# A change to a kernel

A Trainium2 kernel in raw Bass. Each change is traced through the code before it is run; then its result is given, and at the end why.

## The inputs

From the reference program:

~~~python
D_MODEL = 1024
BATCH = 1
SEQ = 512
DEPTH = 1
N_MEM = 256
EPS = 1e-6
GLA_HEADS = 4
GLA_DK = D_MODEL // (2 * GLA_HEADS)
GLA_DV = D_MODEL // GLA_HEADS
GLA_RANK = 16
GLA_GATE_NORM = 16.0
GLA_CHUNK = 64
DSA_HEADS = 8
DSA_KV_HEADS = 2
DSA_HD = D_MODEL // DSA_HEADS
IDX_HEADS = 8
IDX_DIM = 64
TOPK_MAX = 256
Q_BLOCK = 128
REL_BUCKETS = 32
REL_MAX_DIST = 128
X_HEADS = 4
X_HD = D_MODEL // X_HEADS
N_BRANCH = 3
SPLIT_SIZES = (
    GLA_HEADS * GLA_DK,
    GLA_HEADS * GLA_DK,
    GLA_HEADS * GLA_DV,
    GLA_RANK,
    GLA_HEADS * GLA_DV,
    DSA_HEADS * DSA_HD,
    DSA_KV_HEADS * DSA_HD,
    DSA_KV_HEADS * DSA_HD,
    IDX_HEADS * IDX_DIM,
    IDX_DIM,
    IDX_HEADS,
    DSA_HEADS * DSA_HD,
    X_HEADS * X_HD,
    X_HEADS * X_HD,
    N_BRANCH * D_MODEL,
)
W_IN_COLS = 11352
DEPTH_2 = 2
N_A_LAYERS = DEPTH_2 // 2
N_B_LAYERS = DEPTH_2 - N_A_LAYERS
HEAD_DIM = 64
ROPE_THETA = 10000.0
MLSTM_HEADS = 4
MLSTM_DQK = MLSTM_DV // 2
MLSTM_CHUNK = 64
def setup_inputs(seed=0):
    out = dict(first_inputs(seed))
    for name, value in second_inputs(seed + 1).items():
        if name != "x":
            out[name + "_2"] = value
    return out
def setup_inputs(seed=0):
    import zlib
    import numpy as np
    out = dict(_drawn_inputs(seed))
    spreads = {}
    factors = {'g_mem': 5.444,
     'g_mem_2': 3.64,
     'sinks_b_2': 27.334,
     'b_gla_a': 3.147,
     'g_gla': 2.872,
     'g_mlstm_out_2': 3.06,
     'g_kv_2': 8.0}
    for name, (base, spread) in spreads.items():
        noise = np.random.default_rng([zlib.crc32(name.encode()), seed]).standard_normal(out[name].shape)
        drawn = base * np.exp(spread * noise) if base else spread * noise
        out[name] = __import__('jax').numpy.asarray(drawn.astype(out[name].dtype))
    for name, factor in factors.items():
        out[name] = (out[name] * factor).astype(out[name].dtype)
    return out
~~~

## The kernel

This version passes the check below. Parts that the changes do not touch are left out, as marked.

~~~python
import math
from contextlib import ExitStack
import numpy as np
import concourse.bass as bass
from concourse import mybir
F32 = mybir.dt.float32
F32R = mybir.dt.float32r
I32 = mybir.dt.int32
U32 = mybir.dt.uint32
ALU = mybir.AluOpType
ACT = mybir.ActivationFunctionType
AX = mybir.AxisListType
P = 128
# ... lines 14 to 52 left out
def swa_columns():
    order = []
    for block in range(SW_H // 2):
        for half in range(2):
            order.append(6 * (block // 3) + 3 * half + block % 3)
    return order
SWA_ORDER = swa_columns()
def swa_blocks(half):
    return [(t, b) for t in (2 * half, 2 * half + 1) for b in range(0 if t else 1, 2)]
# ... lines 62 to 97 left out
            run("w_in_a", 768, 768)
            full("w_in_a", 2312)
            run("w_in_a", 1536, 768)
        else:
            full("w_kv", 0)
            for c in range(3):
                out.append([("w_in_b", 0, KT, 64 * SWA_ORDER[4 * c + i], 64, 64 * i) for i in range(4)])
                if c == 1:
                    full("w_kv", 256)
            full("w_in_b", 768)
            run("w_mem_kv_1", 0, 2 * C)
        run(f"w_out_{layer}", 0, 1024)
        for c in range(FF // C):
            full(f"w_ffn_in_{layer}", C * c)
            full(f"w_ffn_in_{layer}", FF + C * c)
        for c in range(4):
            for r0, rt in FFN_ROWS:
                full(f"w_ffn_out_{layer}", C * c, r0=r0, rt=rt)
    return out
NS = len(slots())
def first_slot(weight):
    return next(s for s, pieces in enumerate(slots()) if pieces[0][0] == weight)
def slot_width(s):
    return {0: P, first_slot("w_in_a"): GATES}.get(s, C)
PAIRS = FF // C
FIRST, LAST = 2, 2 * PAIRS - 1
PRODUCTS = ([(name, i) for i in range(FIRST, LAST + 1) for name in ("P1", "P2", "P5", "P6", "P4-", "P3-", "P7")]
            + [("P4", LAST), ("P3", LAST)])
DONE = {}
for _name, _i in PRODUCTS:
    if not _name.endswith("-") or _i > FIRST:
# ... lines 129 to 146 stand in the diff
          "act_first": PAIRS - 1, "act_second": PAIRS - 1, "act_hi": PAIRS, "act_lo": PAIRS, "half_hi": 1}
def whole(s):
    return s // 2 - SEVEN // 2 * sum(s >= first_slot(f"w_ffn_in_{layer}") + 2 * PAIRS for layer in range(2))
def value_pieces(c):
    out = []
    for h in range(ML_H):
        a, b = max(C * c, ML_DV * h), min(C * (c + 1), ML_DV * (h + 1))
        if a < b:
            out.append((h, a - ML_DV * h, b - ML_DV * h, a - C * c))
    return out
class Waits:
    def __init__(self, eng, chain):
        self.eng, self.chain, self.at, self.links = eng, chain, {}, 0
    def next(self, sem, by=1):
        self.at[sem.name] = self.at.get(sem.name, 0) + by
        self.eng.wait_ge(sem, self.at[sem.name])
    def link(self, instruction):
        self.links += 1
        instruction.then_inc(self.chain, 1)
        self.eng.wait_ge(self.chain, self.links)
def build(nc, stream, x_in, mem_in, mem2_in, consts, cols, gposts, wup, gmlb, pos_in, line, out):
    ctx = ExitStack()
    with ctx:
        def sb(name, shape, dt=F32):
            return ctx.enter_context(nc.sbuf_tensor(name, shape, dt))
        def region(name, kbytes):
            base = ctx.enter_context(ExitStack())
            def place(tensor, at, shape, dt=F32):
                with ExitStack() as inner:
                    if at:
                        inner.enter_context(nc.sbuf_tensor(f"before_{tensor}", [P, int(at * 256)], F32))
                    return inner.enter_context(nc.sbuf_tensor(tensor, shape, dt))
# ... lines 179 to 181 left out
        raw = sb("raw", [P, 2, KT, C])
# ... lines 183 to 188 left out
        place, close = region("H", 32)
# ... lines 190 to 202 left out
        place, close = region("XR", 16)
# ... lines 204 to 212 left out
        place, close = region("R", 99)
# ... lines 214 to 271 left out
        mo0 = place("mo0", 60, [P, 2, T])
        xpm = place("xpm", 32, [P, 2, NT, M])
        xptm = place("xptm", 40, [P, 2, 2, T])
        yahi = place("yahi", 16, [P, KT, T], F32R)
        yalo = place("yalo", 0, [P, KT, T], F32R)
        ljunk = place("ljunk", 16, [P, ML_DV])
        mk0 = place("mk0", 80, [P, 2, M])
        mv0 = place("mv0", 82, [P, 2, M])
        bhi = place("bhi", 0, [P, KT, T], F32R)
        blo = place("blo", 16, [P, KT, T], F32R)
        sk = place("sk", 32, [P, NT, C])
        sv = place("sv", 36, [P, NT, C])
        sq = place("sq", 40, [P, 3, NT, C])
        qrT = place("qrT", 40, [P, 6, T])
        mqb = place("mqb", 52, [P, 2, T])
        ra = place("ra", 56, [P, NT, C])
        rb = place("rb", 89, [P, NT, C])
        slg0 = place("slg0", 93, [P, 2, 2, C])
        memxb = place("memxb", 70, [P, 2, D])
        memjb = place("memjb", 62, [P, 1, D])
        slg_first = place("slg_first", 66, [P, 2, 2, C])
        so = place("so", 62, [P, 6, T])
        skr = place("skr", 81, [P, NT, C])
        krT = place("krT", 85, [P, 2, T])
        sqra = place("sqra", 32, [P, NT, C])
        xpt1 = [place("xpt1a", 32, [P, 2, T]), place("xpt1b", 81, [P, 2, T])]
        cs = place("cs", 97, [P, 2, NT, 32])
        a32 = place("a32", 0, [P, FFT, T])
        alo = place("alo", 0, [P, FFT, T], F32R)
        ahi = place("ahi", 44, [P, FFT, T], F32R)
        left32 = place("left32", 8, [P, 4, 4, C])
# ... lines 303 to 308 stand in the diff
        PS = ctx.enter_context(nc.psum_tensor("PS", [P, 8, 512], F32))
        hi_places, lo_places = (b_[:, :, :, :].rearrange("p s k c -> p (s k c)").rearrange("p (o k c) -> p o k c", o=8, k=4)
                                for b_ in (whi, wlo))
        def operand_place(name, i, a):
# ... lines 313 to 323 stand in the diff
        gate_act = gated_[:, 0:4, C:T]
        def corner(i, at_):
            if i % 2 == 0:
                return gate_act[:, at_, :]
            return a32[:, i - 1 + at_ // 2, at_ % 2 * C:at_ % 2 * C + C]
        def act_corners(q):
            return a32[:, 2 * q:2 * q + 2, :].rearrange("p j (h t) -> p (j h) t", h=2)
        low = slice(IDX_D, BIAS_ROW + 1)
        ident = K[:, K_ID:K_ID + P]
        u64 = K[:, K_U64:K_U64 + P]
        u128 = K[:, K_U128:K_U128 + P]
        ones = K[:, K_ONE:K_ONE + P]
        swa = K[:, K_SWA:K_SWA + C]
        dcm = K[:, K_DCM:K_DCM + P]
        lcm = K[:, K_LCM:K_LCM + P]
        hot = K[0:BUCKETS, K_HOT:K_HOT + 384]
        inv = K[:, K_INV:K_INV + 32]
        relb_v = V[0:BUCKETS, V_ALL:V_COLS]
        epsv = V[:, V_EPS:V_EPS + 1]
        ss = small[:, 0:16]
        root = small[:, 16:32]
        rstd = small[:, 32:48]
        iwt = small[:, 48:80].rearrange("p (t h) -> p t h", t=NT)
        nmax = small[:, 80:88].rearrange("p (b t) -> p b t", b=2)
        psum_ = small[:, 340:348].rearrange("p (b t) -> p b t", b=2)
        prec = small[:, 360:368].rearrange("p (b t) -> p b t", b=2)
        top8 = small[:, 96:104]
        dec = small[:, 104:136].rearrange("p (h c) -> p h c", h=GLA_H)
        lgt = small[:, 136:168].rearrange("p (t g) -> p t g", t=NT)
        lex = small[:, 184:200].rearrange("p (t h) -> p t h", t=NT)
        lgf = small[:, 200:216].rearrange("p (t h) -> p t h", t=NT)
# ... lines 355 to 375 left out
        S = {}
# ... lines 377 to 397 left out
        for name in COUNTS:
            sem(name)
        def reached(eng, layer):
            def wait(name, count):
                eng.wait_ge(S[name], COUNTS[name] * layer + count)
# ... lines 403 to 405 left out
        def _(pe):
# ... lines 407 to 417 left out
            def gemm_features(hi, lo, groups=(0, P), rows=P, tokens=T, arrival=None, between=None, beside=None):
# ... lines 419 to 421 left out
                for g, c in enumerate(groups):
                    for i, k in enumerate(row_order(m) if arrival is normed else range(KT)):
# ... lines 424 to 433 left out
            def gemm_tokens(hi, lo, width=C, tiles=NT, arrival=None, between=None, beside=None):
# ... lines 435 to 441 left out
                for t in range(tiles):
# ... lines 443 to 445 left out
                    for i, k in enumerate(row_order(m) if arrival is normed_twice else range(KT)):
# ... lines 447 to 470 left out
            def project(hi, lo, first, arrival, parts=(range(4), range(4, KT)), between=None):
                nonlocal n
                for c in range(3):
# ... lines 474 to 480 left out
                    for ks in parts if c == 0 else (range(KT),):
                        if begun == 4 and between:
                            between()
                        for t in range(NT):
                            for i, k in enumerate(ks):
# ... lines 486 to 504 left out
            def turn_normed(src, ready, first=1):
                stored()
                tiles = src.shape[1]
                for t in range(tiles):
                    halved = t == NT - 1
                    w.next(S["xn_half"] if halved else ready)
                    for i, k in enumerate(row_order(m)):
# ... lines 512 to 523 left out
            def cross_head(h, query):
# ... lines 525 to 541 left out
                def values():
                    w.next(S["pt_ready"])
                    for v in range(2):
                        for j in range(2):
                            last = nc.tensor.matmul(PS[:, 6 + v, :], mv[:, j, h * X_HD + v * P:h * X_HD + v * P + P],
                                                    xpt[:, h % 2, j, :], start=(j == 0), stop=(j == 1))
                    last.then_inc(S["pv_psum"], 1)
                return logits, turn, values
            def index_scores(qt, half):
                for h in range(4 * half, 4 * half + 4):
                    if qt > 1 or half:
# ... lines 553 to 695 left out
            def values(u):
                kv, qt = u // NT // 2, u % NT
                w.next(S["pt_ready"])
                if u == 0:
                    pe.wait_ge(pair_free[value_slot % 2], value_slot // 2 + 1)
                for i in range(2):
                    for b in range(qt + 1):
                        last = nc.tensor.matmul(PS[:, 6, i * P:i * P + P], dv[:, b, kv * P:kv * P + P], pt[:, i, b, :],
                                                start=(b == 0), stop=(b == qt))
                last.then_inc(S["pv_psum"], 1)
            def units(first):
                def at(g, late):
                    u = first + g
                    if late:
                        values(u)
# ... lines 711 to 765 left out
            def feed_forward(layer):
# ... lines 767 to 772 left out
                n0, a, free_a, free_b = n, n % 2, m // 2 + 1, (m + 1) // 2 + 1
                bank_a, bank_b = 2 * (m % 2), 2 * ((m + 1) % 2)
                for up in range(2):
# ... lines 776 to 781 left out
                    for j in range(2):
                        for at_, k in enumerate(order):
# ... lines 784 to 793 left out
                def product(i, left, right, bank, begins, ends):
                    o = operand_place(right, i, a)
                    reach("operand_lo", MADE[right, i])
                    for k in range(4):
                        lw, ll = hi_places[:, o, k, :], lo_places[:, o, k, :]
                        rh, rl = (half[:, k, :] for half in left)
# ... lines 800 to 802 left out
                    last.then_inc(S["product_done"], 1)
# ... lines 804 to 811 left out
                def first_block(i):
# ... lines 813 to 816 left out
                    product(i, block(0, 0), "B11", x1(i), True, False)
                def second_block(i):
# ... lines 819 to 822 left out
                    product(i, block(1, 0), "B21", 4, True, True)
                def fifth(i):
# ... lines 825 to 830 left out
                    product(i, left_sum(1), "T1", x3(i), True, False)
                def sixth(i):
# ... lines 833 to 835 left out
                    product(i, left_sum(2), "T2", x1(i), False, False)
                def fourth(i):
                    reach("u3_copied", i - FIRST + 1)
                    product(i, block(1, 1), "T4", x1(i), False, True)
                def third(i):
# ... lines 841 to 843 left out
                    product(i, left_sum(4), "B22", x3(i), False, True)
                def seventh(i):
# ... lines 846 to 848 left out
                    product(i, left_sum(3), "T3", x1(i), False, False)
                for i in range(FIRST, LAST + 1):
# ... lines 851 to 858 left out
                n = n0 + 2 * PAIRS
                def end():
                    fourth(LAST)
                    third(LAST)
# ... lines 863 to 936 left out
            def beside_second_keys(g, late):
# ... lines 938 to 940 left out
                elif (g, late) == (0, 1):
# ... lines 942 to 956 left out
            def heads_step(h, step):
# ... lines 958 to 961 left out
                elif step == 1:
                    w.next(S["lb_ready"])
                    scores(0)
                elif step == 3 and h:
                    w.next(S["hm_ready"])
                    scores(h)
            def beside_first_gate(t):
# ... lines 969 to 973 left out
                elif t == 3:
                    w.next(S["mp_exp"])
                    head_logits(1)
            def beside_second_gate(t):
# ... lines 978 to 980 left out
                elif t == 1:
                    w.next(S["mp_exp"])
                    head_logits(2)
                elif t == 2:
# ... lines 985 to 990 left out
            def beside_third_gate(t):
# ... lines 992 to 994 left out
                elif t == 1:
                    w.next(S["mo_copied"])
                    head_turn(2)
                elif t == 2:
# ... lines 999 to 1018 left out
            def turned_split(k):
                if k == 2:
                    w.next(S["y_lo"], 2)
                elif k in (4, 5, 6):
# ... lines 1023 to 1045 left out
            def logits(u):
                pair_, half = u // 2, u % 2
                if u:
                    w.next(S["lg_ready"])
                for t in (2 * half, 2 * half + 1):
# ... lines 1051 to 1056 left out
            def turn(u):
# ... lines 1058 to 1060 left out
                for i in range(2):
                    for j, (t, b) in enumerate(swa_blocks(u % 2)):
                        last = nc.tensor.transpose(PS[:, 6 + i, j * P:j * P + P], slg[u][:, i, t % 2, b * P:b * P + P], ident)
                last.then_inc(S["p_turned"], 1)
            def values(u):
                w.next(S["pt_ready"])
                if u == 0:
                    pe.wait_ge(pair_free[value_slot % 2], value_slot // 2 + 1)
                for j, (t, b) in enumerate(swa_blocks(u % 2)):
                    for i in range(2):
                        h = SWA_ORDER[2 * (u // 2) + i]
                        ro, kv = slice(SW_HD * (h % 2), SW_HD * (h % 2) + SW_HD), h // 3
                        last = nc.tensor.matmul(PS[ro, 6, (t % 2) * P:(t % 2) * P + P], sv[:, t + b - 1, kv * SW_HD:(kv + 1) * SW_HD],
                                                spt[:, i, j, :], start=(b == 0 or t == 0), stop=(b == 1))
                last.then_inc(S["pv_psum"], 1)
# ... lines 1076 to 1102 left out
            def beside_second_queries(site):
                if site == 5:
                    turn_rotated(sqra)
                elif site == 7:
                    w.next(S["rot_copied"], 2)
                    logits(0)
            def beside_values(site):
                if site == 1:
                    logits(1)
                elif site == 6:
                    turn(0)
            def beside_third_queries(site):
                if site == 0:
                    logits(2)
                elif site == 1:
                    values(0)
                    turn_rotated(skr)
                elif site == 2:
# ... lines 1121 to 1124 left out
                elif site == 3:
                    values(1)
                elif site == 4:
                    logits(4)
                    turn(2)
                elif site == 5:
                    w.next(S["hlo_ready"], 4)
                    turn_memory_half(4)
                    values(2)
                elif site == 7:
                    turn(3)
                    logits(5)
            def beside_memory_queries(site):
                if site == 0:
                    values(3)
                elif site == 1:
                    turn(4)
                elif site == 2:
                    logits(6)
                    values(4)
                    turn_rotated(sqra)
                elif site == 3:
                    logits(7)
                    turn(5)
                elif site == 5:
                    values(5)
                    w.next(S["rot_copied"], 2)
                    logits(8)
                elif site == 6:
                    turn(6)
            def beside_memory_keys(site):
                if site == 0:
                    values(6)
                    logits(9)
                elif site == 2:
                    turn(7)
                elif site == 6:
                    values(7)
                elif site == 7:
                    logits(10)
            def beside_memory_values(site):
                if site == 0:
                    turn(8)
                elif site == 2:
                    values(8)
# ... lines 1170 to 1182 left out
            values(9)
# ... lines 1184 to 1186 left out
            values(10)
# ... lines 1188 to 1195 left out
            values(11)
# ... lines 1197 to 1207 left out
        def _(act):
            w = Waits(act, S["act_chain"])
            n = m = 0
            def copy(out_, in_, scale=1.0, func=ACT.Copy):
                return nc.scalar.activation(out_, in_, func, scale=scale)
            def split(s):
                if s < NS:
# ... lines 1215 to 1218 left out
                    copy(whi[:, s % 2, :, cols_], raw[:, s % 2, :, cols_])\
# ... lines 1220 to 1350 left out
            def index_relu(qt, half):
                for h in range(4 * half, 4 * half + 4):
                    if qt > 1 or half:
# ... lines 1354 to 1449 left out
            for u in range(4 * NT):
# ... lines 1451 to 1453 left out
                elif u in (2, 6, 10):
                    store_features(dq, (u + 2) // 4, DSA_HD ** -0.5, splits=False)
                elif u % 2 == 0:
# ... lines 1457 to 1473 left out
            for h in range(X_H):
                if h + 1 < X_H:
                    store_features(xq, h + 1, X_HD ** -0.5)
                else:
                    z_store()
                cross_turned(h)
                if h + 1 < X_H:
                    cross_exps(h + 1)
                cross_output(h)
            w.next(S["o_copied"], X_H)
            output_upper(xo, 0)
            for c in range(1, 4):
                z_store()
                output_upper(xo, c)
            merge(last=True)
            project(junk1, 4, lambda: memory_roots(memxa, memja, 2))
            def feed_forward(gain, layer, more=True):
                nonlocal n, m
                reach = reached(act, layer)
                n0, a, free_b = n, n % 2, (m + 1) // 2 + 1
                bank_a, bank_b = 2 * (m % 2), 2 * ((m + 1) % 2)
                upper(gain, hhi)
                split(n + 1)
                act.wait_ge(S["hlo_ready"], LOWER[layer])
                for k in range(4, KT):
                    last = copy(h32[:, k, :], PS[:, k, :], V[:, gain + k:gain + k + 1])
                last.then_inc(S["left_kept"], 1)
                computed()
                copy(a32[:, 0:2, :], pair(), func=ACT.Silu).then_inc(pair_free[m % 2], 1)
                n, m = n + 2, m + 2
# ... lines 1504 to 1528 stand in the diff
                operand("T3", FIRST)
                def copy_p1(i):
                    reach("product_done", DONE["P1", i])
                    if i > FIRST:
                        reach("c11_added", i - FIRST)
                    copy(p1_copy, PS[:, bank_a + i % 2, 0:C]).then_inc(S["p1_copied"], 1)
                def copy_u2(i):
                    reach("product_done", DONE["P6", i])
                    if i >= FIRST + 2:
                        reach("c12_added", i - 1 - FIRST)
                    copy(u2_copy[i % 2], PS[:, bank_a + i % 2, 0:C]).then_inc(S["u2_copied"], 1)
                def copy_u3(i):
                    reach("product_done", DONE["P7", i])
                    if i > FIRST:
                        reach("c22_added", i - FIRST)
                    copy(u3_copy, PS[:, bank_a + i % 2, 0:C]).then_inc(S["u3_copied"], 1)
                def take_c21(i):
                    q = i // 2
                    reach("product_done", DONE["P4", i])
                    if i % 2 == 0 and q > 1:
                        reach("act_second", q - 1)
                    copy(corner(i, 1), PS[:, bank_a + i % 2, 0:C], func=ACT.Copy if i % 2 else ACT.Silu)\
                        .then_inc(S["c21_taken"], 1)
                def silu_first(i):
                    reach("c11_added", i - FIRST + 1)
                    reach("c22_added", i - FIRST + 1)
                    copy(gate_act[:, 0::3, :], gate_act[:, 0::3, :], func=ACT.Silu).then_inc(S["silu_first"], 1)
                def silu_second(i):
                    reach("c12_added", i - FIRST + 1)
                    copy(gate_act[:, 2, :], gate_act[:, 2, :], func=ACT.Silu).then_inc(S["silu_second"], 1)
                def upper_act(q):
                    if q:
                        reach("act_first", q)
                        reach("act_second", q)
                    else:
                        act.wait_ge(pair_free[bank_b // 2], free_b)
                    copy(ahi[:, 2 * q:2 * q + 2, :], a32[:, 2 * q:2 * q + 2, :]).then_inc(S["act_hi"], 1)
                def out_split(s, product_):
                    rows = FFT - 2 * KT if s == n0 + 2 * PAIRS else KT
                    act.wait_ge(raw_ready[s % 2], 16 * (s // 2 + 1))
                    reach("product_done", DONE[product_])
                    if rows == KT:
                        copy(whi[:, s % 2, 0:4], raw[:, s % 2, 0:4]).then_inc(S["half_hi"], 1)
                        copy(whi[:, s % 2, 4:KT], raw[:, s % 2, 4:KT]).then_inc(hi_ready[s % 2], 1)
                    else:
                        copy(whi[:, s % 2, 0:rows], raw[:, s % 2, 0:rows]).then_inc(hi_ready[s % 2], 1)
                for i in range(FIRST, LAST + 1):
# ... lines 1576 to 1591 stand in the diff
                        take_c21(i - 1)
                    operand("T4", i)
                    if more_slots:
                        operand("B22", i + 1)
                    if gate_before:
                        silu_second(i - 1)
                    copy_u3(i)
                    if more_slots:
                        operand("T3", i + 1)
                    if i in (6, 10, 14):
                        upper_act((i - 6) // 4)
                n = n0 + 2 * PAIRS
                for q in range(3, 7):
                    upper_act(q)
                take_c21(LAST)
                out_split(n + 1, ("P3", LAST))
                for q in range(7, PAIRS):
                    upper_act(q)
                root_table()
                for c in range(4):
                    for r0, rows in FFN_ROWS:
                        if c == 3 and r0 + rows == FFT:
                            break
                        computed()
                        if r0 + rows == FFT:
                            o_squares(c, PS[:, 4 * ((c + 1) % 2):4 * ((c + 1) % 2) + 4, 0:C], junk2)
                        if c < 3 or r0 == 0:
                            split(n + 2)
                        n += 1
                last_slot(0, junk2, o_ffn, more)
            def store_keys(j):
# ... lines 1623 to 1708 left out
            for before, ks in ((0, row_order(m)[:1]), (1, row_order(m)[1:])):
                split_before = w.at[S["norm_turned"].name] + before
                upper(V_KV, hhi, ks)
                for i, k in enumerate(ks):
# ... lines 1713 to 1732 left out
            def exps(u):
                w.next(S["lg_ready"])
                pair_, half = u // 2, u % 2
                for i in range(2):
                    h = SWA_ORDER[2 * pair_ + i]
                    for t in range(2):
                        j, l_ = 2 * i + t, slg[u][:, i, t, 0 if half or t else P:C]
                        nc.scalar.activation(l_, l_, ACT.Exp, bias=nmax[:, half, j:j + 1], scale=-1.0,
                                             accum_out=psum_[:, half, j:j + 1])
                    last = nc.scalar.activation(esink[:, half, 2 * i:2 * i + 2], nmax[:, half, 2 * i:2 * i + 2], ACT.Exp,
# ... lines 1743 to 1845 left out
        def _(dve):
# ... lines 1847 to 1849 left out
            def split(s):
                if s < NS:
                    dve.wait_ge(hi_ready[s % 2], whole(s) + 1)
                    cols_ = slice(0, slot_width(s))
                    V_.tensor_tensor(wlo[:, s % 2, :, cols_], raw[:, s % 2, :, cols_], whi[:, s % 2, :, cols_], ALU.subtract)\
# ... lines 1855 to 1869 left out
            def norm_last_rows(dst):
# ... lines 1871 to 1873 left out
                for half, signal in ((slice(0, D // 2), "xn_half"), (slice(D // 2, D), "xn_ready")):
                    V_.tensor_scalar(dst[:, t, half], X[:, t, half], rstd[:, at_:at_ + 1], None, ALU.mult).then_inc(S[signal], 1)
# ... lines 1876 to 1878 left out
            def lower(gain, hi, lo, ks=None):
                for k in ks or row_order(m):
                    w.next(S["hhi_ready"])
                    V_.scalar_tensor_tensor(lo[:, k, :], PS[:, k, 0:hi.shape[2]], V[:, gain + k:gain + k + 1],
                                            hi[:, k, :], ALU.mult, ALU.subtract).then_inc(S["hlo_ready"], 1)
            def take_output(o, c, banks, free):
                for half in (slice(0, 2), slice(2, 4)):
                    w.next(S["o_sq"], 2)
                    last = V_.tensor_tensor(o[:, half, c * C:(c + 1) * C], banks[:, half],
                                            gpost[:, c * C:(c + 1) * C].unsqueeze(1).broadcast_to([P, 2, C]), ALU.mult)
                last.then_inc(free, 1)
            def last_slot(o, normed, bank, more):
# ... lines 1891 to 1903 left out
                if quarter:
                    s = n + 1
                    dve.wait_ge(hi_ready[s % 2], whole(s) + 1)
                    V_.tensor_tensor(wlo[:, s % 2, 0:2], raw[:, s % 2, 0:2], whi[:, s % 2, 0:2], ALU.subtract)
# ... lines 1908 to 1912 left out
                elif quarter:
                    V_.tensor_tensor(wlo[:, n % 2, 2:4], raw[:, n % 2, 2:4], whi[:, n % 2, 2:4], ALU.subtract).then_inc(S["lo_half"], 1)
# ... lines 1915 to 1927 left out
            def output_part(src, c, hi, lo_):
                w.next(S["y_hi"])
                V_.tensor_tensor(lo_, src[:, 2 * c:2 * c + 2, :], hi, ALU.subtract).then_inc(S["y_lo"], 1)
# ... lines 1931 to 1939 left out
            def merge(branch, beside=None, ahead=None):
                nonlocal n, m
                for c in range(4):
# ... lines 1943 to 1958 left out
                    if branch == 2:
                        w.next(S["y_hi"])
                        V_.tensor_tensor(dlo[:, 2 * c:2 * c + 2, :], mc, dhi[:, 2 * c:2 * c + 2, :], ALU.subtract)\
                            .then_inc(S["y_lo"], 1)
            def scale(u, p, count, sink=False):
                w.next(S["p_exp"])
                sums, r = psum_[:, u % 2, 0:count], prec[:, u % 2, 0:count]
                if sink:
                    w.link(V_.tensor_tensor(r, sums, esink[:, u % 2, :], ALU.add))
                    sums = r
                w.link(V_.reciprocal(r, sums))
# ... lines 1970 to 1973 left out
            def lower_memory(gain, hi, lo):
                for k in range(KT):
                    w.next(S["hhi_ready"])
                    V_.scalar_tensor_tensor(lo[:, k, :], PS[:, 4 + k % 4, k // 4 * C:k // 4 * C + C], V[:, gain + k:gain + k + 1],
                                            hi[:, k, :], ALU.mult, ALU.subtract).then_inc(S["hlo_ready"], 1)
# ... lines 1979 to 1982 left out
            def index_sum(qt, half):
                score = seen(qt)
                for h in range(4 * half, 4 * half + 4):
# ... lines 1986 to 2015 left out
            V_.scalar_tensor_tensor(la[:, :, :], PS[:, 4:8, :], 0.0, lscr[:, :, :], ALU.min, ALU.subtract)\
# ... lines 2017 to 2149 left out
            w.next(S["o_copied"], X_H)
            z_products(xo)
            merge(2)
            def feed_forward(gain, loads, layer, more=True):
                nonlocal n, m
                reach = reached(dve, layer)
                n0, a = n, n % 2
                bank_a, bank_b = 2 * (m % 2), 2 * ((m + 1) % 2)
                lower(gain, hhi, hlo)
                split(n + 1)
                a11, a12, a21, a22 = (h32[:, 4 * k:4 * k + 4, t * C:t * C + C] for t, k in ((0, 0), (0, 1), (1, 0), (1, 1)))
                s1, s2, s3, s4 = (left32[:, j] for j in range(4))
                reach("left_again", 2)
                reach("left_kept", 1)
                V_.tensor_tensor(s1, a21, a22, ALU.add).then_inc(S["left_sum"], 1)
                V_.tensor_tensor(s3, a11, a21, ALU.subtract).then_inc(S["left_sum"], 1)
                reach("left_sum", 1)
                V_.tensor_tensor(s2, s1, a11, ALU.subtract).then_inc(S["left_sum"], 1)
                reach("left_sum", 3)
                V_.tensor_tensor(s4, a12, s2, ALU.subtract).then_inc(S["left_sum"], 1)
                def late_sum(name, i):
                    s = n0 + i
                    dve.wait_ge(raw_ready[s % 2], 16 * (s // 2 + 1))
                    before = i - 2 if name == "T4" else i - 1
                    if before >= FIRST:
                        reach("operand_lo", MADE[name, before])
                    if name == "T4":
                        reach("sum_made", SUMS["T2", i])
                        reach("late_sum", SUMS["T3", i])
                    b12, b21, b22 = quarter(s, 0, 1), quarter(s, 1, 0), quarter(s, 1, 1)
# ... lines 2180 to 2199 stand in the diff
                V_.tensor_tensor(a32[:, 0:2, :], PS[:, bank_b:bank_b + 2, :], a32[:, 0:2, :], ALU.mult)\
                    .then_inc(pair_free[bank_b // 2], 1)
                n, m = n + 2, m + 2
                left(4, 4)
                operand("B22", FIRST)
                late_sum("T3", FIRST)
                late_sum("T4", FIRST)
                operand("T3", FIRST)
                def add_c11(i):
                    if i > FIRST and i % 2 == 0:
                        reach("act_first", i // 2 - 1)
                    reach("product_done", DONE["P2", i])
                    reach("p1_copied", i - FIRST + 1)
                    V_.tensor_tensor(corner(i, 0), PS[:, 4, 0:C], p1_copy, ALU.add).then_inc(S["c11_added"], 1)
                def add_c22(i):
                    if i > FIRST and i % 2 == 0:
                        reach("act_first", i // 2 - 1)
                    reach("product_done", DONE["P5", i])
                    reach("u3_copied", i - FIRST + 1)
                    V_.tensor_tensor(corner(i, 3), PS[:, bank_b + i % 2, 0:C], u3_copy, ALU.add).then_inc(S["c22_added"], 1)
                def add_c12(i):
                    if i > FIRST and i % 2 == 0:
                        reach("act_second", i // 2 - 1)
                    reach("product_done", DONE["P3", i])
                    reach("u2_copied", i - FIRST + 1)
                    V_.tensor_tensor(corner(i, 2), PS[:, bank_b + i % 2, 0:C], u2_copy[i % 2], ALU.add).then_inc(S["c12_added"], 1)
                def act_first(i):
                    q = i // 2
                    reach("silu_first", q)
                    reach("c11_added", i - FIRST + 1)
                    reach("c22_added", i - FIRST + 1)
                    V_.tensor_tensor(act_corners(q)[:, 0::3, :], act_corners(q)[:, 0::3, :], gate_act[:, 0::3, :], ALU.mult)\
                        .then_inc(S["act_first"], 1)
                def act_second(i):
                    q = i // 2
                    reach("silu_second", q)
                    reach("c21_taken", i - FIRST + 1)
                    reach("c12_added", i - FIRST + 1)
                    V_.tensor_tensor(act_corners(q)[:, 1:3, :], act_corners(q)[:, 1:3, :], gate_act[:, 1:3, :], ALU.mult)\
                        .then_inc(S["act_second"], 1)
                def lower_act(q):
                    reach("act_hi", q + 1)
                    V_.tensor_tensor(alo[:, 2 * q:2 * q + 2, :], a32[:, 2 * q:2 * q + 2, :], ahi[:, 2 * q:2 * q + 2, :], ALU.subtract)\
                        .then_inc(S["act_lo"], 1)
                def out_split(s):
                    rows = FFT - 2 * KT if s == n0 + 2 * PAIRS else KT
                    first = 0
                    if rows == KT:
                        reach("half_hi", 1)
                        V_.tensor_tensor(wlo[:, s % 2, 0:4], raw[:, s % 2, 0:4], whi[:, s % 2, 0:4], ALU.subtract)
                        first = 4
                    dve.wait_ge(hi_ready[s % 2], whole(s) + 1)
                    V_.tensor_tensor(wlo[:, s % 2, first:rows], raw[:, s % 2, first:rows], whi[:, s % 2, first:rows], ALU.subtract)\
                        .then_inc(lo_ready[s % 2], 1)
                for i in range(FIRST, LAST + 1):
                    more_slots = i < LAST
                    up_before = i > FIRST and i % 2 == 0
                    if i > FIRST:
# ... lines 2258 to 2270 stand in the diff
                        out_split(n0 + 2 * PAIRS)
                    operand("T4", i)
                    if i > FIRST:
                        add_c12(i - 1)
                    if up_before:
                        act_second(i - 1)
                    if more_slots:
                        operand("B22", i + 1)
                        operand("T3", i + 1)
                    if i in (6, 10, 14):
                        lower_act((i - 6) // 4)
                n = n0 + 2 * PAIRS
                add_c22(LAST)
                for q in range(3, 7):
                    lower_act(q)
                act_first(LAST)
                add_c12(LAST)
                out_split(n + 1)
                act_second(LAST)
                for q in range(7, PAIRS):
                    lower_act(q)
                dve.wait_ge(S["gpost_loaded"], 16 * loads)
                for c in range(4):
                    for r0, rows in FFN_ROWS:
                        if c == 3 and r0 + rows == FFT:
                            break
                        if r0 + rows == FFT:
                            take_output(o_ffn, c, PS[:, 4 * ((c + 1) % 2):4 * ((c + 1) % 2) + 4, 0:C], S["ffo_free"])
                        if c < 3 or r0 == 0:
                            split(n + 2)
# ... lines 2301 to 2344 left out
            def lower_heads(c, b):
                for i in range(2):
                    k = 2 * c + i
                    w.next(S["y_hi"])
                    V_.scalar_tensor_tensor(yalo[:, k, :], PS[:, b + i, :], gml[:, k:k + 1], yahi[:, k, :],
                                            ALU.mult, ALU.subtract).then_inc(S["y_lo"], 1)
# ... lines 2351 to 2357 left out
            V_.scalar_tensor_tensor(lgf, lgt[:, :, 4:8], 0.0, lex, ALU.min, ALU.subtract).then_inc(S["logf_ready"], 1)
            w.next(S["cl_psum"])
            for t in range(NT):
                last = V_.tensor_tensor(bi[:, t, t, :], lgt[:, t, 0:4], PS[:, 4, 4 * t:4 * t + 4], ALU.subtract)
# ... lines 2362 to 2438 left out
            def rotate_sums(dst, turned=0):
# ... lines 2440 to 2442 left out
                V_.tensor_tensor(y[:, :, :, 0, :], xc[:, :, :, 0, :], xs[:, :, :, 0, :], ALU.subtract)
                V_.tensor_tensor(y[:, :, :, 1, :], xc[:, :, :, 1, :], xs[:, :, :, 1, :], ALU.add).then_inc(S["rope_done"], 1)
                w.next(S["rope_done"])
            def peaks(u):
# ... lines 2447 to 2449 left out
                half = u % 2
                for i in range(2):
                    h = SWA_ORDER[2 * (u // 2) + i]
                    for t in range(2):
                        k0, j = 0 if half or t else P, 2 * i + t
                        last = V_.tensor_tensor_reduce(slg[u][:, i, t, k0:], PS[:, 4 + i, t * C + k0:(t + 1) * C], swa[:, k0:],
                                                       -1.0, nsink[:, h:h + 1], ALU.add, ALU.min, nmax[:, half, j:j + 1])
# ... lines 2457 to 2468 left out
            def lower_half(first):
                b = 2 * ((m + 1) % 2)
                for i in range(4):
                    w.next(S["hhi_ready"])
                    k = first + i
                    V_.scalar_tensor_tensor(mlob[:, k, :], PS[:, b + i % 2, i // 2 * C:i // 2 * C + C], V[:, V_MEM1 + k:V_MEM1 + k + 1],
                                            mhib[:, k, :], ALU.mult, ALU.subtract).then_inc(S["hlo_ready"], 1)
# ... lines 2476 to 2534 left out
        def _(pool):
# ... lines 2536 to 2540 left out
            def second_half(stage, s):
                pool.wait_ge(S["xn_ready"], NT * (stage + 1))
                pool.wait_ge(hi_ready[s % 2], whole(s) + 1)
                pool.tensor_tensor(wlo[:, s % 2, 4:KT], raw[:, s % 2, 4:KT], whi[:, s % 2, 4:KT], ALU.subtract)
                w.next(S["lo_half"])
                pool.memset(small[:, 500:501], 0.0).then_inc(lo_ready[s % 2], 1)
            def block_sums(layer):
                reach = reached(pool, layer)
                n0 = first_slot(f"w_ffn_in_{layer}")
# ... lines 2550 to 2552 left out
                def block_sum(name, i):
                    s = n0 + i
                    before = i - 1
                    pool.wait_ge(raw_ready[s % 2], 16 * (s // 2 + 1))
                    if before >= FIRST:
                        reach("operand_lo", MADE[name, before])
                    if name == "T2":
                        reach("sum_made", SUMS["T1", i])
                        if before >= FIRST:
                            reach("late_sum", SUMS["T4", before])
                    elif i > FIRST:
                        reach("sum_made", SUMS["T2", i - 1])
                    b11, b12, b22 = quarter(s, 0, 0), quarter(s, 0, 1), quarter(s, 1, 1)
                    x, y = (b12, b11) if name == "T1" else (b22, plain_sum("T1", i))
                    pool.tensor_tensor(plain_sum(name, i), x, y, ALU.subtract).then_inc(S["sum_made"], 1)
                def release(i):
                    s = n0 + i
                    reach("operand_lo", MADE["B22", i])
                    reach("late_sum", SUMS["T4", i])
                    pool.memset(small[:, 502 + i % 2:503 + i % 2], 0.0).then_inc(lo_ready[s % 2], 1)
                for i in range(FIRST, LAST + 1):
                    block_sum("T1", i)
                    block_sum("T2", i)
                    if i > FIRST:
                        release(i - 1)
                release(LAST)
# ... lines 2579 to 2615 left out
        def _(sp):
# ... lines 2617 to 2621 left out
            sp.dma_start(raw[:, 0, :, 0:P], stream[0, 0].rearrange("p (k c) -> p k c", k=KT)[:, :, 0:P]).then_inc(raw_ready[0], 16)
            sp.wait_ge(S["x_loaded3"], 16)
            sp.dma_start(raw[:, 1], stream[0, 1]).then_inc(raw_ready[1], 16)
# ... lines 2625 to 2630 left out
            with sp.Fori(1, NS // 2) as i:
                for p in range(2):
                    sp.wait_ge(lo_ready[p], i)
                    sp.dma_start(raw[:, p], stream[bass.ds(i, 1), p]).then_inc(raw_ready[p], 16)
            if NS % 2:
                sp.wait_ge(lo_ready[0], NS // 2)
                sp.dma_start(raw[:, 0], stream[NS // 2, 0]).then_inc(raw_ready[0], 16)
# ... lines 2638 to 2662 left out
def kernel(**inputs):
# ... lines 2664 to 2673 left out
    for s, pieces in enumerate(slots()):
        for name, row, tiles, column, width, place in pieces:
# ... lines 2676 to 2707 left out
~~~

## The check

Each version is built for the chip and then run in the instruction-level simulator with its race detector on. The run must end, and the outputs must be finite and agree with the reference within bounds. A version can fail by a data race, a semaphore race, a deadlock, NaN or inf, wrong values, a read of memory that it has not written, or a refusal by the build. The simulator fills memory that was never written with NaN and refuses most reads of bytes that still belong to an earlier tile.

## Change 1, to the kernel above

~~~diff
--- before.py
+++ after.py
@@ -129,18 +129,20 @@
         DONE[_name[:2], _i - _name.endswith("-")] = len(DONE) + 1
 MADE = {}
 for _i in range(FIRST, LAST + 2):
-    for _name in ("B11", "B21", "T1", "T2", "T4-", "B22", "T3"):
-        if _name == "T4-" and _i > FIRST:
-            MADE["T4", _i - 1] = len(MADE) + 1
-        elif _name != "T4-" and _i <= LAST:
-            MADE[_name, _i] = len(MADE) + 1
+    for _names in (("B11", "B21"), ("T1", "T2"), ("T4-",), ("B22",), ("T3",)):
+        _count = max(MADE.values(), default=0) + 1
+        if _names == ("T4-",) and _i > FIRST:
+            MADE["T4", _i - 1] = _count
+        elif _names != ("T4-",) and _i <= LAST:
+            for _name in _names:
+                MADE[_name, _i] = _count
 SUMS = {}
 for _i in range(FIRST, LAST + 1):
     for _at, _name in enumerate(("T1", "T2", "T3", "T4")):
         SUMS[_name, _i] = 2 * (_i - FIRST) + _at % 2 + 1
 SEVEN = LAST + 1 - FIRST
 LOWER = (5 * KT, 9 * KT)
-COUNTS = {"product_done": len(DONE), "operand_hi": len(MADE), "operand_lo": len(MADE), "sum_made": 2 * (LAST - 1), "late_sum": 2 * (LAST - 1),
+COUNTS = {"product_done": len(DONE), "operand_hi": max(MADE.values()), "operand_lo": max(MADE.values()), "sum_made": 2 * (LAST - 1), "late_sum": 2 * (LAST - 1),
           "left_kept": 1, "left_again": 2, "left_sum": 4, "left_hi": 4, "left_lo": 4,
           "p1_copied": SEVEN, "u2_copied": SEVEN, "u3_copied": SEVEN, "c21_taken": SEVEN, "c11_added": SEVEN,
           "c22_added": SEVEN, "c12_added": SEVEN, "silu_first": PAIRS - 1, "silu_second": PAIRS - 1,
@@ -303,6 +305,7 @@
         h32 = place("h32", 24, [P, KT, T])
         shi, slo = ([place(f"s{half}{j + 1}", 56 + 8 * j + 4 * i, [P, 4, C], F32R) for j in range(4)]
                     for i, half in enumerate(("hi", "lo")))
+        two_sums = place("two_sums", 88, [P, 8, P])
         sums = {name: place(name, 88 + 2 * j, [P, 4, P]) for j, name in enumerate(("T1", "T2", "T3", "T4a", "T4b"))}
         close()
         slg = [slg0, slg_first] + [slg0, slg1] * 5
@@ -313,11 +316,20 @@
             b = 1 - a
             return {"B11": 4 * a, "B21": 4 * a + 1, "T1": 4 * a + 2, "T2": 4 * a + 3,
                     "T3": 4 * b, "T4": 4 * b + 1, "B22": 4 * b + 2 + i % 2}[name]
+        def places(half, name, i, a):
+            o = operand_place(name, i, a)
+            if name in ("B11", "T1"):
+                return half[:, o:o + 2].rearrange("p o k c -> p (o k) c")
+            return half[:, o]
         def quarter(slot, k, c):
             return raw[:, slot % 2, 4 * k:4 * k + 4, c * P:c * P + P]
         def plain_sum(name, i):
             return sums[{"T4": "T4a" if i % 2 else "T4b"}.get(name, name)][:, :, :]
         def operand32(name, i, n0):
+            if name == "B11":
+                return raw[:, (n0 + i) % 2, :, 0:P]
+            if name == "T1":
+                return two_sums[:, :, :]
             return plain_sum(name, i) if name[0] == "T" else quarter(n0 + i, int(name[1]) - 1, int(name[2]) - 1)
         p1_copy, u3_copy = copies[:, 0, C:T], copies[:, 3, C:T]
         u2_copy = [copies[:, 1 + i, C:T] for i in range(2)]
@@ -1504,25 +1516,23 @@
                 def operand(name, i):
                     s, o = n0 + i, operand_place(name, i, a)
                     if name[0] == "T":
-                        reach("sum_made" if name in ("T1", "T2") else "late_sum", SUMS[name, i])
+                        reach("sum_made" if name == "T1" else "late_sum", SUMS["T2" if name == "T1" else name, i])
                     else:
                         act.wait_ge(raw_ready[s % 2], 16 * (s // 2 + 1))
-                    last = {"B11": ("P1", i - 1), "B21": ("P2", i - 1), "T1": ("P5", i - 1), "T2": ("P6", i - 1),
+                    last = {"B11": ("P2", i - 1), "T1": ("P6", i - 1),
                             "T3": ("P7", i - 1), "T4": ("P4", i - 1), "B22": ("P3", i - 2)}[name]
                     if last in DONE:
                         reach("product_done", DONE[last])
                     else:
                         act.wait_ge(slot_used[o // 4], whole(n0 + (o // 4 + a) % 2) + 1)
-                    copy(hi_places[:, o], operand32(name, i, n0)).then_inc(S["operand_hi"], 1)
+                    copy(places(hi_places, name, i, a), operand32(name, i, n0)).then_inc(S["operand_hi"], 1)
                 def left(j):
                     reach("left_sum", (1, 3, 2, 4).index(j) + 1)
                     copy(shi[j - 1][:, :, :], left32[:, j - 1]).then_inc(S["left_hi"], 1)
                 operand("B11", FIRST)
-                operand("B21", FIRST)
                 left(1)
                 operand("T1", FIRST)
                 left(2)
-                operand("T2", FIRST)
                 left(3)
                 left(4)
                 operand("B22", FIRST)
@@ -1576,16 +1586,13 @@
                     more_slots = i < LAST
                     gate_before = i > FIRST and i % 2
                     copy_p1(i)
-                    if more_slots:
-                        operand("B11", i + 1)
                     if gate_before:
                         silu_first(i - 1)
                     if more_slots:
-                        operand("B21", i + 1)
-                        operand("T1", i + 1)
+                        operand("B11", i + 1)
                     copy_u2(i)
                     if more_slots:
-                        operand("T2", i + 1)
+                        operand("T1", i + 1)
                     else:
                         out_split(n0 + 2 * PAIRS, ("P6", LAST))
                     if i > FIRST:
@@ -2180,20 +2187,17 @@
                     x, y = (b22, b12) if name == "T3" else (b21, plain_sum("T2", i))
                     V_.tensor_tensor(plain_sum(name, i), x, y, ALU.subtract).then_inc(S["late_sum"], 1)
                 def operand(name, i):
-                    o = operand_place(name, i, a)
                     reach("operand_hi", MADE[name, i])
-                    V_.tensor_tensor(lo_places[:, o], operand32(name, i, n0), hi_places[:, o], ALU.subtract)\
-                        .then_inc(S["operand_lo"], 1)
+                    V_.tensor_tensor(places(lo_places, name, i, a), operand32(name, i, n0), places(hi_places, name, i, a),
+                                     ALU.subtract).then_inc(S["operand_lo"], 1)
                 def left(j, nth):
                     reach("left_hi", nth)
                     V_.tensor_tensor(slo[j - 1][:, :, :], left32[:, j - 1], shi[j - 1][:, :, :], ALU.subtract)\
                         .then_inc(S["left_lo"], 1)
                 operand("B11", FIRST)
-                operand("B21", FIRST)
                 left(1, 1)
                 operand("T1", FIRST)
                 left(2, 2)
-                operand("T2", FIRST)
                 left(3, 3)
                 dve.wait_ge(pair_free[bank_a // 2], m // 2 + 1)
                 dve.wait_ge(slot_used[(n0 + 1) % 2], whole(n0 + 1) + 1)
@@ -2258,13 +2262,10 @@
                         add_c22(i - 1)
                     if up_before:
                         act_first(i - 1)
+                    add_c11(i)
                     if more_slots:
                         operand("B11", i + 1)
-                    add_c11(i)
-                    if more_slots:
-                        operand("B21", i + 1)
                         operand("T1", i + 1)
-                        operand("T2", i + 1)
                         late_sum("T3", i + 1)
                         late_sum("T4", i + 1)
                     else:
~~~

### Trace

1. The diff, hunk by hunk.
- `MADE`: B11/B21 share one count and T1/T2 share one. `COUNTS` for `operand_hi` and `operand_lo` becomes `max(MADE.values())`.
- New `two_sums` at 88 KiB, `[P, 8, P]`, over `sums`.
- New `places`: two adjacent places for B11 and T1. `operand32` returns `raw[:, s % 2, :, 0:P]` and `two_sums`.
- ACT `operand`: T1 waits for `SUMS["T2"]`, B11 for P2, T1 for P6. The B21 and T2 calls are removed.
- ACT loop: B11 moves after `silu_first`, T1 after `copy_u2`.
- DVE `operand` uses `places`. The B21 and T2 calls are removed.
- DVE loop: `add_c11(i)` moves ahead of B11.

2. Counts. At `_i=2`: B11=B21=1, T1=T2=2, T4- is skipped, B22=3, T3=4. At `_i=3`: 5, 6, T4(2)=7, B22=8, T3=9. `FFT` = 22 follows from `ahi` at 44 KiB, so PAIRS=11 and LAST=21. At `_i=21`: 95, 96, T4(20)=97, 98, 99. At `_i=22`: T4(21)=100. Both engines issue B11, T1, B22, T3 in the prologue (1 to 4), then per trip B11(i+1), T1(i+1), T4(i), B22(i+1), T3(i+1). The last trip issues only T4(21). The total is 4+19·5+1=100, which equals the maximum, so the layer-1 offset is right. Each semaphore has one incrementing engine.

3. Shapes. `hi_places` is `[P, 8, 4, 128]`, since each half holds 2·8·256 = 4096 elements. B11 takes places 4a and 4a+1, T1 takes 4a+2 and 4a+3, and each merges to `[P, 8, 128]`. In `raw[:, s, :, 0:P]`, k 0–3 is `quarter(s,0,0)`=B11 and k 4–7 is `quarter(s,1,0)`=B21, matching place order. `two_sums` covers 88–92 KiB, with T1 at 88–90 and T2 at 90–92, again in order. It ends below T4b's end at 98 KiB, so no space is added. All operands are SBUF from partition 0, legal on ACT and DVE.

4. ACT overwriting places that PE reads. B11(i+1) writes the places read by P1(i) and P2(i), and waits for P2(i). T1(i+1) covers P5(i) and P6(i), and waits for P6(i). `PRODUCTS` orders P1, P2, P5, P6. The Trainium skill, "TensorE: Matmul & The Clock Gate", states that matmuls start and end in program order, so the later count covers the earlier product. At i=FIRST both places of a pair lie in slot a, and the same `slot_used[o // 4]` wait applies. DVE's lo write follows `operand_hi`, so it inherits these waits.

5. Pool overwriting sums. `block_sum("T1", i)` waits for `operand_lo` ≥ MADE[T1, i-1], raised by the merged DVE subtract, which itself followed ACT's copy of both halves. T2 uses the same count and keeps `late_sum` SUMS[T4, before]. ACT waits for `sum_made` ≥ SUMS[T2, i] (2 at i=2, 40 at i=21), and `block_sum("T2")` waited for T1, so both halves are complete before the read.

6. Raw slot release. `release(i)` waits for MADE[B22, i] (3, 8, …, 98), above the B11/B21 count (1, 5, …, 95). The refill DMA follows the merged reads.

7. Can the new order deadlock? Trip i=2:
- ACT: `copy_p1(2)` needs P1(2). B11(3) needs P2(2) and raw. `copy_u2(2)` needs P6(2). T1(3) needs P6(2) and Pool's T2(3).
- P1, P2, P5 and P6 of trip 2 need `operand_lo` 1, 1, 2, 2, all from the prologue.
- Pool's T2(3) needs `operand_lo` 2 and `late_sum` T4(2), also from the prologue.
- DVE: `add_c11(2)` needs P2(2) and `p1_copied`, both ahead of ACT's B11(3). DVE then follows ACT.

Middle trip i=11:
- `silu_first(10)` needs c11(10) and c22(10). `add_c22(10)` is first in DVE's trip 11 and needs P5(10) and `u3_copied`, both from trip 10.
- Pool's T1(12) needs raw slot 12, which needs `release(10)`. Pool issues that after `block_sum(11)`, and it needs B22(10) and T4 sum 10, done in DVE's trip 9.
- ACT's B11(12) waits for P2(11). If P2(11) waits for bank 4 to be freed by `add_c11(10)`, that add sits first in DVE's trip 10.

The extra waits in `first_block`, `second_block`, `fifth` and `sixth` are left out. The old ACT order already placed the P2(i) wait (B21) after `silu_first` and the P6(i) wait (T2) after `copy_u2`. The merged calls stand at those same points, so ACT waits for no later product than before. DVE's B11(i+1) now comes after `add_c11(i)`, which depends on nothing from trip i+1. The last trip has no merged calls. No cycle appears.

8. Neighbours. The removed calls carried waits for raw, P1/P5 and `sum_made`, and each is covered by the merged call (steps 4 and 5). `add_c11(i)` now directly follows `act_first(i-1)` or `add_c22(i-1)`. For even i it writes `gate_act[:, 0]`, which `act_first(i-1)` reads, and `reach("act_first", i // 2 - 1)` orders it: at i=4 the count is 1, raised by `act_first(3)`. For odd i it writes an `a32` corner that differs from the `gate_act` slot written by `add_c22(i-1)`.

9. Who writes `two_sums`? Pool writes through `plain_sum(name, i)`, the tensors named "T1" and "T2". No line writes under the name `two_sums`. ACT's `operand("T1", FIRST)` is its first access, and it is a read. The question is whether the simulator tracks ownership by name or by address.
- The simulator refuses most reads of bytes that still belong to an earlier tile. Here `two_sums` is placed before `sums`, and the bytes were last written as T1 and T2.
- The printed code has other overlays. `alo` and `a32` share offset 0, but `lower_act` reads `a32` (written as `a32`) and writes `alo`, which PE then reads as `alo`. `ahi` is written by `upper_act` before it is read. `hi_places` are views of the same `whi` handle.
- Every printed overlay is therefore written under a name before being read under it. This read is the first that crosses names.
- The Trainium skill does not say how aliased tensors are tracked. No line closes this suspicion: the bytes at 88–92 KiB belong to T1 and T2 when they are read as `two_sums`.

10. Weighing. Counts, shapes, write-after-read orders and the wait graph all close. The one open fault is the read of `two_sums`, which occurs on every schedule, in layer 0's feed-forward prologue on ACT. On hardware the bytes would be right. Under the check's ownership rule, the read is expected to be refused as data of another tile. A pass remains possible if ownership follows addresses only. The forecast is a refused read at `operand("T1", FIRST)`.

Verdict before the run: it reads memory that it has not written, or goes out of bounds (chance of passing: 25 in 100).

### Result

The version read memory that it had not written, or went out of bounds.

~~~text
RuntimeError: Attempt to read data for sbuf tensor two_sums (id: 236) accessed memory that's potentially conflicting with
  - T1 (line 180, 
~~~

## Trying a fix

Step 9 found it: the message names `two_sums` (id: 236) as read and `T1` (line 180, where the text is cut) as conflicting. A repair that keeps the merged reads must write and read both halves through one tensor; making T1 and T2 views inside `plain_sum` covers every printed user.

~~~diff
--- before.py
+++ after.py
@@ -307,5 +307,5 @@
                     for i, half in enumerate(("hi", "lo")))
         two_sums = place("two_sums", 88, [P, 8, P])
-        sums = {name: place(name, 88 + 2 * j, [P, 4, P]) for j, name in enumerate(("T1", "T2", "T3", "T4a", "T4b"))}
+        sums = {name: place(name, 92 + 2 * j, [P, 4, P]) for j, name in enumerate(("T3", "T4a", "T4b"))}
         close()
         slg = [slg0, slg_first] + [slg0, slg1] * 5
@@ -325,4 +325,7 @@
             return raw[:, slot % 2, 4 * k:4 * k + 4, c * P:c * P + P]
         def plain_sum(name, i):
+            if name in ("T1", "T2"):
+                first = 4 if name == "T2" else 0
+                return two_sums[:, first:first + 4, :]
             return sums[{"T4": "T4a" if i % 2 else "T4b"}.get(name, name)][:, :, :]
         def operand32(name, i, n0):
~~~

Pool now writes `two_sums[:, 0:4, :]` and `two_sums[:, 4:8, :]`, so the merged reads use the tensor that was written. T3, T4a and T4b keep 92, 94 and 96 KiB, and the total stays at 98. Counts and waits are unchanged. The remaining risk is a hidden fault in the merged waits, or a left-out use of `sums["T1"]`. Both look unlikely, so a pass is expected. Chance of passing: 86 in 100.

The patched version passed the check.

The run confirms that both halves, written and read through `two_sums`, pass the check in both layers. The patch only quiets the check: `two_sums[:, 0:4, :]` and `two_sums[:, 4:8, :]` are the bytes that `T1` and `T2` held, and no wait or engine order moved; the patched version was not run on a chip. The merged pairs are kept, and nothing is given up.

## Why change 1 failed

The deciding rule is the check's: most reads are refused while their bytes still belong to another tensor, and the result shows that the tensor counts, not the address. Before the change the sums' Pool writes and all their printed reads went through `plain_sum(name, i)`. By the code, the bytes coincide and `reach("sum_made", ...)` orders the read after both writes, so only the checker objects.

The trace in hindsight. Step 9 decided it, and the result settles its question and step 10's doubt: ownership follows the tensor. Step 9 argued "This read is the first that crosses names" from a few overlays, with much code left out; the pass of the kernel before the change, under the same rule, bears it out. The 100 counts of step 2 recount correctly. Step 7 rested on the left-out waits of `first_block`, `second_block`, `fifth` and `sixth`, and put its bank 4 wait under an "If"; the patched version keeps that order and ends in the simulator, which settles the deadlock doubt there. One remark in step 7 is false: `add_c11(10)` does not sit first in DVE's trip 10, because `add_c22(9)` and `act_first(9)` come before it, in line with step 8. Step 8 is also wrong that the removed calls carried the waits for P1 and P5: the removed B21 and T2 calls waited for P2 and P6, while P1 and P5 were the waits of the kept B11 and T1 calls, which now wait for P2 and P6. Neither slip affected the verdict.

To carry over. When a change reads bytes through another tensor placed over them, check that those bytes were last written through that same tensor or a view of it; the right address and the right waits do not satisfy this check.
